# Hybrid block: bidirectional state-space scan, depthwise convolutions, gated feed-forward network

A Trainium2 kernel in Tile, and a series of changes to it. Each change is traced through the code, then its result is given.

The kernel normalises 1040 rows, projects them with weights split into a high and a low float32r part, and forms each product from three matmuls accumulated in PSUM. `load_w` stages raw weights through two `wraw` slots, and `next_w` keeps one weight pair fetched ahead. After the convolutions in `cv`, `backward` and the `Chunk` objects scan each of four groups in chunks of at most 128 tokens; `SEQ` interleaves the stages of the previous, current and next chunk with steps of a background generator that runs gate projections and the first output product. A chunk's gated output `y` is normalised per row, transposed and stored in `d_vn`, which `load_vn` later reads as a matmul operand. The framework orders engines by tile accesses and frees a slot when every access to its tile has finished; under `strict` the matmuls of the scan are also tied in program order.

## The inputs

The reference program's inputs, by name, type and shape:

~~~text
x: float32 [1, 1024, 1024]
meta_tokens: float32 [16, 1024]
norm_mix: float32 [1, 1024]
w_in: float32 [1, 1024, 9280]
conv_dw_w: float32 [1, 31, 1024]
conv_dw_b: float32 [1, 1024]
conv_ln_g: float32 [1, 1024]
conv_ln_b: float32 [1, 1024]
conv_out_w: float32 [1, 1024, 1024]
ssm_conv_w: float32 [1, 7, 3072]
ssm_conv_b: float32 [1, 3072]
dt_bias_f: float32 [1, 32]
dt_bias_b: float32 [1, 32]
a_log_f: float32 [1, 32]
a_log_b: float32 [1, 32]
ssm_d: float32 [1, 32]
ssm_norm_w: float32 [1, 2048]
ssm_out_w: float32 [1, 2048, 1024]
w_o: float32 [1, 1024, 1024]
norm_ffn: float32 [1, 1024]
w_gate: float32 [1, 1024, 2816]
w_up: float32 [1, 1024, 2816]
w_down: float32 [1, 2816, 1024]
norm_final: float32 [1024]
~~~

## The kernel

This version passes the check below. Parts that the changes do not touch are left out, as marked.

~~~python
from contextlib import ExitStack
from itertools import cycle
import concourse.bass as bass
import concourse.tile as tile
from concourse import mybir
from concourse._compat import with_exitstack
F32 = mybir.dt.float32
F32R = mybir.dt.float32r
AF = mybir.ActivationFunctionType
ALU = mybir.AluOpType
PSUM = bass.MemoryType.PSUM
DRAM = bass.MemoryType.DRAM
P = 128
D = 1024
KC = D // P
T = 1024
NM = 16
TT = T + NM
NTT = T // P
NCH = NTT + 1
DI = 2048
G = 4
HG = 8
HD = 64
CG = HG * HD
NH = G * HG
FF = 2816
NFF = FF // P
KCONF = 31
KSSM = 7
NPC = 6
HDN = 0
DCN = 3
PARTS = (2, 5)
SEQ = "LsDbS0O5t3e4b7eT1VCeM62b"
BGW = (0.15, 0.46, 0.29, 0.58, 1.05, 0.14, 0.62, 0.01)
BG0, BGI = 1.1, 4
ENG = dict(xw="g", xd="v", yy="g", ysz="v", sd="g")
BUFS = dict(xw=4, cc=3, vt=2, s_bl=2, gg=4, e=2, xt=2, btf=5)
LOA, LOB, LOC, LOD = "gg", "vv", "gv", "gv"
EPS = 1e-6
O_VAL, O_GATE, O_Z, O_XS, O_B, O_C, O_DT, O_GC, O_GS = 0, 1024, 2048, 4096, 6144, 6656, 7168, 7232, 8256
CH3 = ((0, 352), (352, 352), (704, 336))
HALF = ((0, 512), (512, 512))
def chunk_span(c):
    return (0, NM) if c == 0 else (NM + (c - 1) * P, P)
@with_exitstack
def tile_hybrid_block(
# ... lines 49 to 52 left out
    w_o, norm_ffn, w_gate, w_up, w_down, norm_final, out,
):
    nc = tc.nc
    V, S, GP, PE, SP = nc.vector, nc.scalar, nc.gpsimd, nc.tensor, nc.sync
    x = x[0]
    out = out[0]
    dram = ctx.enter_context(tc.tile_pool(name="dram", bufs=1, space=DRAM))
    const = ctx.enter_context(tc.tile_pool(name="const", bufs=1))
    wts = ctx.enter_context(tc.tile_pool(name="wts", bufs=2))
    lead = ctx.enter_context(tc.tile_pool(name="lead", bufs=1, side="right"))
    lead.tile([P, 8], F32, name="lead")
    small = ctx.enter_context(tc.tile_pool(name="small", bufs=4))
    d_x = [dram.tile([P, 4, TT], F32, name=f"d_x{g}") for g in range(G)]
    d_b = [dram.tile([P, TT], F32, name=f"d_b{g}") for g in range(G)]
    d_c = [dram.tile([P, TT], F32, name=f"d_c{g}") for g in range(G)]
    d_xt = [dram.tile([NCH, P, CG], F32, name=f"d_xt{g}") for g in range(G)]
    d_bt = [dram.tile([NCH, P, P], F32, name=f"d_bt{g}") for g in range(G)]
    d_sb = [dram.tile([NCH, P, CG], F32, name=f"d_sb{g}") for g in range(G)]
    d_sz = [dram.tile([NTT, P, CG], F32, name=f"d_sz{g}") for g in range(G)]
    d_vn = [dram.tile([P, 4, T], F32, name=f"d_vn{g}") for g in range(G)]
    d_gc = dram.tile([KC, P, T], F32, name="d_gc")
    d_gs = dram.tile([KC, P, T], F32, name="d_gs")
    d_cs = dram.tile([P, T], F32, name="d_cs")
    d_p = dram.tile([KC, P, T], F32, name="d_p")
    d_a = dram.tile([KC, P, T], F32, name="d_a")
    ones = const.tile([P, P], F32, name="ones")
    GP.memset(ones, 1.0)
    nhalf = const.tile([P, 16], F32, name="nhalf")
    GP.memset(nhalf, -0.5)
    ident = const.tile([P, P], F32, name="ident")
    m_le = const.tile([P, P], F32R, name="m_le")
    m_ge = const.tile([P, P], F32R, name="m_ge")
    ones_r = const.tile([P, P], F32R, name="ones_r")
    GP.memset(ones_r.bitcast(F32), 1.0)
    u_gt = const.tile([P, P], F32R, name="u_gt")
    u_lt = const.tile([P, P], F32R, name="u_lt")
    def mask(dst, src, mult, step, op):
        GP.affine_select(out=dst, in_=src, pattern=[[step, P]], compare_op=op, fill=0.0, base=0,
                         channel_multiplier=mult)
    mask(ident, ones, 1, -1, ALU.is_equal)
    mask(m_le, ones, -1, 1, ALU.is_ge)
    mask(m_ge, ones, 1, -1, ALU.is_ge)
    mask(u_gt, ones, 1, -1, ALU.is_gt)
    mask(u_lt, ones, -1, 1, ALU.is_gt)
    def rstd_of(dst, ss, n, scale):
        GP.tensor_scalar(out=dst, in0=ss, scalar1=scale, scalar2=EPS, op0=ALU.mult, op1=ALU.add)
        GP.tensor_tensor(out=dst, in0=dst, in1=nhalf[:n, : dst.shape[-1]], op=ALU.pow)
    plan = []
    ready = []
    def load_w(view, lo):
        a, b = view.shape[1], view.shape[2]
        wh = wts.tile([P, 2048], F32R, name="wh", tag="wh")
        wl = wts.tile([P, 2048], F32R, name="wl", tag="wl")
        h3 = wh[:, : a * b].rearrange("p (a b) -> p a b", b=b)
        l3 = wl[:, : a * b].rearrange("p (a b) -> p a b", b=b)
        st = a // 2
        for i in range(2):
            raw = wts.tile([P, 1024], F32, name="wraw", tag="wraw", bufs=2)
            r3 = raw[:, : st * b].rearrange("p (a b) -> p a b", b=b)
            SP.dma_start(out=r3, in_=view[:, i * st:(i + 1) * st, :])
            sl = slice(i * st, (i + 1) * st)
            S.copy(out=h3[:, sl], in_=r3)
            (V if lo[i] == "v" else GP).tensor_tensor(out=l3[:, sl], in0=r3, in1=h3[:, sl].bitcast(F32), op=ALU.subtract)
        return h3, l3
    def next_w(key):
        while plan and len(ready) < 2:
            k, view, lo = plan.pop(0)
            ready.append((k, load_w(view, lo)))
        k, w = ready.pop(0)
        assert k == key, (k, key)
        return w
    def wview(w, c0, n):
        return w[:, c0:c0 + n].rearrange("(k p) n -> p k n", p=P)
    w_in0 = w_in[0]
    def add_plan(key, w, c0, lo, n=256):
        plan.append((key, wview(w, c0, n), lo))
    add_plan("dt", w_in0, O_DT, "gg", P)
    add_plan("z0", w_in0, O_Z, "gg")
    add_plan("z1", w_in0, O_Z + 256, "gg")
    AP = [(k.rstrip("0123456789"), int(k[-1])) for k in
# ... lines 133 to 136 left out
    BGP = [(k, i) for i in range(4) for k in ("gc", "gs")]
    for k, i in BGP:
        add_plan(f"{k}{i}", w_in0, {"z": O_Z, "gc": O_GC, "gs": O_GS}[k] + 256 * i, LOB)
    for nm, w in (("s0", ssm_out_w[0][0:1024]), ("s1", ssm_out_w[0][1024:2048]), ("c", conv_out_w[0]), ("o", w_o[0])):
        for i in range(4):
            add_plan(f"{nm}{i}", w, 256 * i, LOB if nm == "s0" else LOC)
    def plan_down(i):
        plan.append((f"wd{i}", w_down[0][256 * i:256 * i + 256, :].rearrange("(k p) n -> p k n", p=P), LOD))
    for i in range(NFF // 2):
        add_plan(f"wg{i}", w_gate[0], 256 * i, LOD)
        add_plan(f"wu{i}", w_up[0], 256 * i, LOD)
        if i:
            plan_down(i - 1)
    plan_down(NFF // 2 - 1)
    last_mm = [None]
    strict = [False]
    def tie(mm):
        if strict[0]:
            tc.add_manual_dep(mm.ins, last_mm[0].ins.name,
                              mybir.DependencyInfo(mybir.DependencyClass.NoSync, mybir.DependencyReason.DATA),
                              reason="order")
        last_mm[0] = mm
    def matmul(out_, **kw):
        tie(PE.matmul(out_, **kw))
    def transpose(out_, in_, ident_):
        tie(PE.transpose(out_, in_, ident_))
    def mm3_parts(ps, wh, wl, oph, opl, parts):
        K = len(wh)
        for k in range(K):
            for i, (a, b) in enumerate(((wh[k], oph[k]), (wh[k], opl[k]), (wl[k], oph[k]))):
                matmul(ps, lhsT=a, rhs=b, start=(k == 0 and i == 0), stop=(k == K - 1 and i == 2))
            if k + 1 in parts:
                yield
    def mm3(*args):
        for _ in mm3_parts(*args, ()):
            pass
    NPR = 80
    pr = const.tile([P, NPR + 248 + 168], F32, name="pr")
    R_NM, R_NF, R_CB, R_LG, R_LB, R_SB, R_SN = 0, 8, 16, 24, 32, 40, 64
    R_CW, R_SW = NPR, NPR + 248
    dch = const.tile([P, 16], F32, name="dch")
    dtb = const.tile([2 * NH, 16], F32, name="dtb")[:, 0:1]
    psA_ctx = ExitStack()
    psA = psA_ctx.enter_context(tc.tile_pool(name="psA", bufs=1, space=PSUM))
    ps_now = [psA, dict(mm=6, tp=2)]
    def ps_mm():
        return ps_now[0].tile([P, 512], F32, name="mm", tag="mm", bufs=ps_now[1]["mm"])
    def ps_tp():
        return ps_now[0].tile([P, 512], F32, name="tp", tag="tp", bufs=ps_now[1]["tp"])
    def prm(r, i):
        return pr[:, r + i:r + i + 1]
    sc_ctx = ExitStack()
    sc = sc_ctx.enter_context(tc.tile_pool(name="ssd_const", bufs=1))
    hn_ctx = ExitStack()
    hnp = hn_ctx.enter_context(tc.tile_pool(name="hn", bufs=1, side="right"))
    hnh = [hnp.tile([P, TT], F32R, name=f"hnh{k}") for k in range(KC)]
    hnl = [hnp.tile([P, TT], F32R, name=f"hnl{k}") for k in range(KC)]
    def rms_stat(junk, src, n):
        ss = small.tile([P, 1], F32, name="ss")
        rs = small.tile([P, 1], F32, name="rs")
        S.activation(out=junk[:n], in_=src[:n], func=AF.Square, accum_out=ss[:n])
        rstd_of(rs[:n], ss[:n], n, 1.0 / D)
        return rs
    def rms_rows(dst, src, n):
        rs = rms_stat(dst, src, n)
        V.tensor_scalar(out=dst[:n], in0=src[:n], scalar1=rs[:n], scalar2=None, op0=ALU.mult)
    def proj(wh, wl, j, spans, ps_of=None):
        for t0, n in spans:
            ps = (ps_of or ps_mm)()
            yield from mm3_parts(ps[:, :n], [wh[:, k, j * P:(j + 1) * P] for k in range(KC)],
                                 [wl[:, k, j * P:(j + 1) * P] for k in range(KC)],
                                 [h[:, t0:t0 + n] for h in hnh], [h[:, t0:t0 + n] for h in hnl],
                                 PARTS if ps_of else ())
            yield t0, n, ps
    def z_block(b, pool, ps_of, pool_w=2):
        wh, wl = next_w(f"z{b}")
        for i in range(NTT):
# ... lines 214 to 219 left out
            zt = pool.tile([P, 512], F32, name="w512", tag="w512", bufs=pool_w)[:, :256]
# ... lines 221 to 224 left out
    dt = sc.tile([P, NCH, 2 * NH], F32, name="dt")
    adh = sc.tile([P, NCH, 2 * NH], F32R, name="adh")
    adl = sc.tile([P, NCH, 2 * NH], F32R, name="adl")
    ea = sc.tile([P, NCH, 2 * NH], F32, name="ea")
    wd = sc.tile([P, NCH, 2 * NH], F32, name="wd")
    dec = sc.tile([P, NCH, 2 * NH], F32, name="dec")
    F_, B_ = slice(0, NH), slice(NH, 2 * NH)
    dp_ctx = ExitStack()
    dp = dp_ctx.enter_context(tc.tile_pool(name="dtp", bufs=1))
    u = dp.tile([2 * NH, TT], F32, name="u")
    def dt_chain():
        adt = dp.tile([P, NCH, 2 * NH], F32, name="adt")
        al = dp.tile([P, 2 * NH], F32, name="al")
# ... lines 238 to 240 left out
        raw = dp.tile([P, NCH, 2 * NH], F32, name="raw")
# ... lines 242 to 250 left out
        q = dp.tile([P, NCH, 2 * NH], F32, name="q")
        z = dp.tile([P, NCH, 2 * NH], F32, name="zz")
        z2 = dp.tile([P, NCH, 2 * NH], F32, name="z2")
# ... lines 254 to 271 left out
    with tc.tile_pool(name="xload", bufs=2) as xl:
        xr = [xl.tile([P, D], F32, name=f"xr{c}", bufs=1) for c in range(NCH)]
        prow = xl
        def put_rows(name, n, parts, dst):
            t = prow.tile([P, P], F32, name=name, bufs=1)
            r = 0
            for ap in parts:
                SP.dma_start(out=t[r:r + ap.shape[0]], in_=ap)
                r += ap.shape[0]
            ps = ps_tp()
            PE.transpose(ps[:, :n], t[:n], ident[:n, :n])
            V.tensor_copy(out=pr[:, dst:dst + n], in_=ps[:, :n])
        def load_x(c):
            n = chunk_span(c)[1]
            SP.dma_start(out=xr[c][:n], in_=meta_tokens if c == 0 else x[(c - 1) * P:c * P])
# ... lines 287 to 297 left out
        def norm_cols(grp):
            xn = []
            for c in grp:
                n = chunk_span(c)[1]
                t = xl.tile([P, D], F32, name="xn", bufs=5)
# ... lines 303 to 315 left out
        def dt_proj(grp):
            g0 = chunk_span(grp[0])[0]
            w = sum(chunk_span(c)[1] for c in grp)
            for t0, n, ps in proj(*wdt, 0, ((g0, w),)):
                V.tensor_scalar(out=u[:, t0:t0 + n], in0=ps[:2 * NH, :n], scalar1=dtb, scalar2=None, op0=ALU.add)
# ... lines 321 to 349 left out
    def decays():
        def sums(dst, dsl, m):
            ps = ps_tp()
            for i, a_ in enumerate((adh, adl)):
                PE.matmul(ps[:, :NCH * NH], lhsT=m, rhs=a_[:, :, dsl], start=(i == 0), stop=(i == 1))
            S.activation(out=dst[:, :, dsl], in_=ps[:, :NCH * NH].rearrange("p (c h) -> p c h", h=NH), func=AF.Exp)
        sums(ea, F_, m_le)
        sums(ea, B_, m_ge)
        yield
        sums(wd, F_, u_gt)
        sums(wd, B_, u_lt)
        yield
        sums(dec, F_, ones_r)
        sums(dec, B_, ones_r)
        V.tensor_tensor(out=wd, in0=wd, in1=dt, op=ALU.mult)
        yield
    SPAN_R = ((NM, 512), (NM + 512, 512))
    psA_ctx.close()
    psB_ctx = ExitStack()
    psB = psB_ctx.enter_context(tc.tile_pool(name="psB", bufs=1, space=PSUM))
    ps_now[:] = [psB, dict(mm=4, tp=1)]
    cv_ctx = ExitStack()
    cv = cv_ctx.enter_context(tc.tile_pool(name="cv", bufs=2))
    csum = cv.tile([P, T], F32, name="csum", bufs=1)
    xps = [cv.tile([P, TT + 6], F32, name=f"xp{i}", bufs=1) for i in range(4)]
    aps = [cv.tile([P, TT + 15], F32, name=f"ap{i}", bufs=1) for i in range(3)]
    for t in xps:
        GP.memset(t[:, :3], 0.0)
        GP.memset(t[:, TT + 3:], 0.0)
    for t in aps:
        GP.memset(t[:, TT:], 0.0)
    rings = {"xp": cycle(xps), "ap": cycle(aps)}
    later = []
    def after(n, fn):
        later.append([n, fn])
    def tick():
        for e_ in later:
            e_[0] -= 1
        while later and later[0][0] <= 0:
            later.pop(0)[1]()
    def conv(out_, src, w, taps, n, bias, add=None):
        acc = psB.tile([P, 1536], F32, name="acc", tag="acc", bufs=1)[:, :n]
        sl = lambda k: src[:, taps[k]:taps[k] + n]
        if bias is None:
            V.tensor_scalar(out=acc, in0=sl(0), scalar1=w(0), scalar2=None, op0=ALU.mult)
        else:
            V.tensor_scalar(out=acc, in0=sl(0), scalar1=w(0), scalar2=bias, op0=ALU.mult, op1=ALU.add)
        for k in range(1, len(taps)):
            last = k == len(taps) - 1 and add is None
            V.scalar_tensor_tensor(out=out_ if last else acc, in0=sl(k), scalar=w(k), in1=acc,
# ... lines 400 to 403 left out
    def conf_gate(b):
        w = next_w(f"g{b}")
        for j in range(2):
            sg = cv.tile([P, TT], F32, name="sg", bufs=2)
            for t0, n, ps in proj(*w, j, CH3):
                S.activation(out=sg[:, t0:t0 + n], in_=ps[:, :n], func=AF.Sigmoid)
            sgs.append(sg)
            tick()
    def conf_val(b):
        w = next_w(f"v{b}")
        for j in range(2):
            sg = sgs.pop(0)
            ap = next(rings["ap"])
            for t0, n, ps in proj(*w, j, CH3):
                with tc.high_priority():
                    V.tensor_tensor(out=ap[:, t0:t0 + n], in0=ps[:, :n], in1=sg[:, t0:t0 + n], op=ALU.mult)
            conformer(2 * b + j, ap)
            tick()
    def conformer(i, ap):
        w = lambda k: pr[:, R_CW + k * 8 + i:R_CW + k * 8 + i + 1]
        part = None
        for k in range(KCONF - NPC, KCONF):
            src = ap[:, 1 + k:1 + k + T]
            t = cv.tile([P, T], F32, name="tap", bufs=4)
            if k < KCONF - 2:
                S.activation(out=t, in_=src, func=AF.Copy, scale=w(k))
            else:
                GP.tensor_scalar(out=t, in0=src, scalar1=w(k), scalar2=None, op0=ALU.mult)
            if part is not None:
                GP.tensor_tensor(out=t, in0=t, in1=part, op=ALU.add)
            part = t
        acc = cv.tile([P, T], F32, name="cacc", bufs=2)
        conv(acc, ap, w, list(range(1, 1 + KCONF - NPC)), T, prm(R_CB, i), add=part)
        def done():
            SP.dma_start(out=d_a[i], in_=acc)
            if i == 0:
                GP.tensor_copy(out=csum, in_=acc)
            else:
                GP.tensor_tensor(out=csum, in0=csum, in1=acc, op=ALU.add)
            if i == KC - 1:
                SP.dma_start(out=d_cs, in_=csum)
        after(6, done)
    def ssm_tile(t, w, j, dst):
        xp = next(rings["xp"])
        for t0, n, ps in proj(*w, j, CH3):
            S.copy(out=xp[:, 3 + t0:3 + t0 + n], in_=ps[:, :n])
        xa = cv.tile([P, TT], F32, name="xa", bufs=3)
        wk = lambda k: pr[:, R_SW + k * 24 + t:R_SW + k * 24 + t + 1]
        conv(xa, xp, wk, list(range(KSSM)), TT, None)
        def done():
            S.activation(out=xa, in_=xa, func=AF.Silu, bias=prm(R_SB, t))
            S.dma_start(out=dst, in_=xa)
        after(2, done)
        tick()
    def gate_block(key, b, dst, pool, ps_of, pool_w=2):
        w = next_w(f"{key}{b}")
        for j in range(2):
            for done in proj(*w, j, SPAN_R, ps_of):
                if done is None:
                    yield
                    continue
                t0, n, ps = done
                gt = pool.tile([P, 512], F32, name="w512", tag="w512", bufs=pool_w)
                S.copy(out=gt, in_=ps)
                SP.dma_start(out=dst[2 * b + j, :, t0 - NM:t0 - NM + n], in_=gt)
                yield
    def bc_block(b):
        w = next_w(f"bc{b}")
        for j in range(2):
            g = 2 * (b // 2) + j
            ssm_tile(16 + 4 * (b % 2) + g, w, j, (d_b, d_c)[b % 2][g])
    def xs_block(b):
        w = next_w(f"x{b}")
        for j in range(2):
            t = 2 * b + j
            ssm_tile(t, w, j, d_x[t // 4][:, t % 4, :])
    def z_in_turn(i):
        for n_, _ in enumerate(z_block(i, cv, ps_mm, 3)):
            if n_ % 4 == 3:
                tick()
# ... lines 484 to 493 left out
    psp = ctx.enter_context(tc.tile_pool(name="psp", bufs=1, space=PSUM))
    PSB = dict(mm=1, tp=2, yo=2, ss=1, yd=1, cb=1)
    ps_ring = cycle(("mm", "yo", "ss", "cb", "yo", "yd"))
    bg_ring = [cycle(("mm", "ss", "yd"))]
    def pb(tag):
        return psp.tile([P, 512], F32, name=tag, tag=tag, bufs=PSB[tag])
    def pc():
        return pb(next(ps_ring))
    sd_ctx = ExitStack()
    sd = sd_ctx.enter_context(tc.tile_pool(name="sd", bufs=2))
    opp_box = []
    def op_tile():
        h = opp_box[0].tile([P, 512], F32R, name="oph", tag="oph")
        l = opp_box[0].tile([P, 512], F32R, name="opl", tag="opl")
        return h, l
    def split(dst, src, lo_eng):
        S.copy(out=dst[0], in_=src)
        lo_eng.tensor_tensor(out=dst[1], in0=src, in1=dst[0].bitcast(F32), op=ALU.subtract)
    def load_vn(kh):
        op = []
        for hh in range(2):
            for k in range(KC):
                raw = wts.tile([P, 1024], F32, name="wraw", tag="wraw", bufs=2)[:, :512]
                SP.dma_start(out=raw, in_=d_vn[2 * kh + k // 4][:, k % 4, hh * 512:(hh + 1) * 512])
                h, l = op_tile()
                w = prm(R_SN, KC * kh + k)
                S.activation(out=h, in_=raw, func=AF.Copy, scale=w)
                V.scalar_tensor_tensor(out=l, in0=raw, scalar=w, in1=h.bitcast(F32), op0=ALU.mult, op1=ALU.subtract)
                op.append((h, l))
        return op
    def gemm(op, key, ps_of, parts=()):
        for b in range(4):
            wh, wl = next_w(f"{key}{b}")
            for hh in range(2):
                for j in range(2):
                    js = slice(j * P, (j + 1) * P)
                    ps = ps_of()
                    yield from mm3_parts(ps, [wh[:, k, js] for k in range(KC)], [wl[:, k, js] for k in range(KC)],
                                         [t[0] for t in op[hh * KC:(hh + 1) * KC]],
                                         [t[1] for t in op[hh * KC:(hh + 1) * KC]], parts)
                    yield 2 * b + j, hh, ps
    def background():
        for k, i in BGP:
            if k == "z":
                yield from z_block(i, sd, ps_bg, 2)
            else:
                yield from gate_block(k, i, d_gc if k == "gc" else d_gs, sd, ps_bg)
        hn_ctx.close()
        opp_box.append(ctx.enter_context(tc.tile_pool(name="ops", bufs=16, side="right")))
        op = load_vn(0)
        yield
        for done in gemm(op, "s0", ps_bg, PARTS):
            if done is None:
                yield
                continue
            i, hh, ps = done
            pt = sd.tile([P, 512], F32, name="w512", tag="w512", bufs=2)
            S.copy(out=pt, in_=ps)
            SP.dma_start(out=d_p[i, :, hh * 512:(hh + 1) * 512], in_=pt)
            yield
    ps_bg = lambda: pb(next(bg_ring[0]))
    bg = background()
    bg_acc = [0.0]
    strict[0] = True
    def step_bg(n):
        bg_acc[0] += n
        while bg_acc[0] >= 1:
            bg_acc[0] -= 1
            next(bg, None)
    def hbc(t, c, h0, nh, n, w):
        return t[:n, c, h0:h0 + nh].unsqueeze(2).broadcast_to([n, nh, w])
    v3 = lambda t, w=HD: t.rearrange("p (h w) -> p h w", w=w)
    def scaled_x(xt, c, h0, n):
        xw = sd.tile([P, CG], F32, name="xw", bufs=BUFS["xw"])
        (GP if ENG["xw"] == "g" else V).tensor_tensor(out=v3(xw[:n]), in0=v3(xt[:n]), in1=hbc(wd, c, h0, HG, n, HD), op=ALU.mult)
        return xw
    def split_over(t):
        h, l = sd.tile([P, CG], F32R, name="sbh", bufs=1), t.bitcast(F32R)
        S.copy(out=h, in_=t)
        V.tensor_tensor(out=l, in0=t, in1=h.bitcast(F32), op=ALU.subtract)
        return h, l
    def split_small(t):
        h, l = (sd.tile([P, P], F32R, name=n_, bufs=BUFS["cc"]) for n_ in ("cch", "ccl"))
        S.copy(out=h, in_=t)
        V.tensor_tensor(out=l, in0=t, in1=h.bitcast(F32), op=ALU.subtract)
        return h, l
    def state_step(s_old, bt, xw, c, h0, n, name):
        st = pb("yo")
        matmul(st, lhsT=bt[:n], rhs=xw[:n], start=True, stop=True)
        s_new = sd.tile([P, CG], F32, name=name)
        if s_old is None:
            V.tensor_copy(out=s_new, in_=st)
        else:
            (GP if ENG["sd"] == "g" else V).tensor_tensor(out=v3(s_new), in0=v3(s_old), in1=hbc(dec, c, h0, HG, P, HD), op=ALU.mult)
            V.tensor_tensor(out=s_new, in0=s_new, in1=st, op=ALU.add)
        return s_new
    def backward(g):
        hb = NH + g * HG
        s_b = None
        for c in range(NCH - 1, -1, -1):
            t0, n = chunk_span(c)
            xc = sd.tile([P, 4, P], F32, name="xc", bufs=3)
            SP.dma_start(out=xc[:, :, :n], in_=d_x[g][:, :, t0:t0 + n])
            bc = sd.tile([P, P], F32, name="bc")
# ... lines 598 to 601 left out
            xt = sd.tile([P, CG], F32, name="xt", bufs=BUFS["xt"])
# ... lines 603 to 607 left out
            bt = sd.tile([P, P], F32, name="bt", bufs=BUFS["btf"])
# ... lines 609 to 618 left out
    def first_state(g):
        xt = sd.tile([P, CG], F32, name="xt", bufs=BUFS["xt"])
        SP.dma_start(out=xt[:NM], in_=d_xt[g][0, :NM])
        bt = sd.tile([P, P], F32, name="bt", bufs=BUFS["btf"])
        SP.dma_start(out=bt[:NM], in_=d_bt[g][0, :NM])
        xw = scaled_x(xt, 0, g * HG, NM)
        def go():
            state[g] = state_step(None, bt, xw, 0, g * HG, NM, "s_f")
        return go
    class Chunk:
        def __init__(self, g, c):
            self.g, self.c = g, c
            self.hf, self.hb = g * HG, NH + g * HG
        def sel(self, dst, src, h0, back):
            GP.affine_select(out=dst, in_=hbc(src, self.c, h0, 4, P, P), pattern=[[0, 4], [-1 if back else 1, P]],
                             compare_op=ALU.is_ge, fill=0.0, base=0, channel_multiplier=1 if back else -1)
        def load(self):
            g, c = self.g, self.c
            self.first = first_state(g) if c == 1 else None
            t0 = chunk_span(c)[0]
            self.xt = sd.tile([P, CG], F32, name="xt", bufs=BUFS["xt"])
            SP.dma_start(out=self.xt, in_=d_xt[g][c])
            self.bt = sd.tile([P, P], F32, name="bt", bufs=BUFS["btf"])
            SP.dma_start(out=self.bt, in_=d_bt[g][c])
            bc = sd.tile([P, P], F32, name="bc")
            SP.dma_start(out=bc, in_=d_b[g][:, t0:t0 + P])
            self.cc = sd.tile([P, P], F32, name="cc", bufs=3)
            SP.dma_start(out=self.cc, in_=d_c[g][:, t0:t0 + P])
            ps = pb("cb")
            matmul(ps[:, :P], lhsT=bc, rhs=self.cc, start=True, stop=True)
            self.cbf, self.cbb = ps[:, P:2 * P], ps[:, 2 * P:3 * P]
            V.tensor_tensor(out=self.cbf, in0=ps[:, :P], in1=m_le.bitcast(F32), op=ALU.mult)
            V.tensor_tensor(out=self.cbb, in0=ps[:, :P], in1=m_ge.bitcast(F32), op=ALU.mult)
            self.e, self.gg = [], []
            self.weigh(0)
            self.ccs = split_small(self.cc)
        def weigh(self, h4):
            gg = sd.tile([P, 4, P], F32, name="gg", bufs=BUFS["gg"])
            hs_ = lambda h0, h: dt[:, self.c, h0 + h4 + h:h0 + h4 + h + 1]
            for h in range(4):
                S.activation(out=gg[:, h], in_=self.cbf, func=AF.Copy, scale=hs_(self.hf, h))
            for h in range(4):
                V.scalar_tensor_tensor(out=gg[:, h], in0=self.cbb, scalar=hs_(self.hb, h), in1=gg[:, h],
                                       op0=ALU.mult, op1=ALU.add)
            self.gg.append(gg)
        def select(self, h4):
            self.sels = []
            if h4:
                self.weigh(h4)
            for src in (adh, adl):
                for back in (0, 1):
                    s_ = sd.tile([P, 4, P], F32R, name="sel", bufs=4)
                    self.sel(s_, src.bitcast(F32), (self.hb if back else self.hf) + h4, back)
                    self.sels.append(s_)
        def scores(self, h4):
            ss = pb("ss")
            for q_, s_ in enumerate(self.sels):
                matmul(ss, lhsT=(u_gt, u_lt)[q_ % 2], rhs=s_.rearrange("p h l -> p (h l)"),
                          start=(q_ == 0), stop=(q_ == 3))
            e = sd.tile([P, 4, P], F32, name="e", bufs=BUFS["e"])
            S.activation(out=e.rearrange("p h l -> p (h l)"), in_=ss, func=AF.Exp)
            V.tensor_tensor(out=e, in0=e, in1=self.gg[h4 // 4], op=ALU.mult)
            self.e.append(e)
        def outputs(self):
            g, c = self.g, self.c
            if self.first:
                self.first()
            t0 = chunk_span(c)[0]
            xc = sd.tile([P, 4, P], F32, name="xc", bufs=3)
            SP.dma_start(out=xc, in_=d_x[g][:, :, t0:t0 + P])
            self.sz = sd.tile([P, CG], F32, name="sz")
            SP.dma_start(out=self.sz, in_=d_sz[g][c - 1])
            if c < NCH - 1:
                s_bl = sd.tile([P, CG], F32, name="s_bl", bufs=BUFS["s_bl"])
                SP.dma_start(out=s_bl, in_=d_sb[g][c])
            if c < NCH - 1:
                self.xw = scaled_x(self.xt, c, self.hf, P)
                s_bl = split_over(s_bl)
            yd = pb("yd")
            for h in range(HG):
                matmul(yd[(h % 2) * HD:(h % 2 + 1) * HD, (h // 2) * P:(h // 2 + 1) * P],
                          lhsT=self.xt[:, h * HD:(h + 1) * HD], rhs=self.e[h // 4][:, h % 4, :], start=True, stop=True)
            self.ydt = xc
            (GP if ENG["xd"] == "g" else V).tensor_tensor(out=xc, in0=xc, in1=dch[:, 4 * g:4 * g + 4].unsqueeze(2).broadcast_to([P, 4, P]), op=ALU.mult)
            V.tensor_tensor(out=self.ydt, in0=yd.rearrange("p (a l) -> p a l", l=P), in1=xc, op=ALU.add)
            self.s_bl = s_bl if c < NCH - 1 else None
        def off_diag(self):
            g, c, s_bl = self.g, self.c, self.s_bl
            self.y = sd.tile([P, CG], F32, name="y", bufs=3)
            yo = pb("yo")
            matmul(yo, lhsT=self.cc, rhs=state[g], start=True, stop=True)
            V.tensor_tensor(out=v3(self.y), in0=v3(yo), in1=hbc(ea, c, self.hf, HG, P, HD), op=ALU.mult)
            if c < NCH - 1:
                yo = pb("yo")
                for q_, (i, j) in enumerate(((0, 0), (0, 1), (1, 0))):
                    matmul(yo, lhsT=self.ccs[i], rhs=s_bl[j], start=(q_ == 0), stop=(q_ == 2))
                y2 = sd.tile([P, CG], F32, name="y2", tag="vt", bufs=BUFS["vt"])
                V.tensor_tensor(out=v3(y2), in0=v3(yo), in1=hbc(ea, c, self.hb, HG, P, HD), op=ALU.mult)
                (GP if ENG["yy"] == "g" else V).tensor_tensor(out=self.y, in0=self.y, in1=y2, op=ALU.add)
        def carry(self):
            if self.c < NCH - 1:
                state[self.g] = state_step(state[self.g], self.bt, self.xw, self.c, self.hf, P, "s_f")
        def norm(self):
            ydk = pb("tp")
            for j in range(4):
                transpose(ydk[:, j * P:(j + 1) * P], self.ydt[:, j], ident)
            V.tensor_tensor(out=self.y, in0=ydk, in1=self.y, op=ALU.add)
            (GP if ENG["ysz"] == "g" else V).tensor_tensor(out=self.y, in0=self.y, in1=self.sz, op=ALU.mult)
            s1 = small.tile([P, 1], F32, name="ss")
            rs = small.tile([P, 1], F32, name="rs")
            S.activation(out=self.sz, in_=self.y, func=AF.Square, accum_out=s1)
            rstd_of(rs, s1, P, 1.0 / CG)
            S.activation(out=self.y, in_=self.y, func=AF.Copy, scale=rs)
        def store(self):
            g, i = self.g, self.c - 1
            vps = pb("tp")
            for j in range(4):
                transpose(vps[:, j * P:(j + 1) * P], self.y[:, j * P:(j + 1) * P], ident)
            vt = sd.tile([P, 4, P], F32, name="vt", tag="vt", bufs=BUFS["vt"])
            S.copy(out=vt, in_=vps.rearrange("p (a l) -> p a l", l=P))
            SP.dma_start(out=d_vn[g][:, :, i * P:(i + 1) * P], in_=vt)
    step_bg(BGI)
    for n_, _ in enumerate(backward(0)):
        if n_ == 3 * NCH - 9:
            bg_ring[0] = cycle(("mm",))
        step_bg(BG0)
    chunks = [Chunk(g, c) for g in range(G) for c in range(1, NCH)]
    NCK = len(chunks)
# ... lines 747 to 753 left out
    for f in range(NCK + 1):
        cur = chunks[f] if f < NCK else None
        nxt = chunks[f + 1] if f + 1 < NCK else None
        old = chunks[f - 1] if f else None
        if f % NTT == 0:
            nb = backward(f // NTT + 1) if f // NTT + 1 < G else iter(())
        ahead = lambda: next(nb, None)
        extra = ahead if f % NTT < 2 else (lambda: None)
        work = dict(
            L=lambda: nxt and nxt.load(), s=lambda: nxt and nxt.select(0), S=lambda: nxt and nxt.scores(0),
            t=lambda: nxt and nxt.select(4), T=lambda: nxt and nxt.scores(4),
            D=lambda: cur and cur.outputs(), O=lambda: cur and cur.off_diag(), C=lambda: cur and cur.carry(),
            M=lambda: cur and cur.norm(), V=lambda: old and old.store(), b=ahead, e=extra)
        for k in SEQ:
            if k in work:
                work[k]()
            else:
                step_bg(BGW[int(k)])
    bg_ring[0] = cycle(("mm", "ss", "yd", "cb"))
    step_bg(1000)
    strict[0] = False
    sd_ctx.close()
    sc_ctx.close()
    mg_ctx = ExitStack()
    mg = mg_ctx.enter_context(tc.tile_pool(name="mg", bufs=2))
    part = [mg.tile([P, T], F32, name=f"part{i}", bufs=1) for i in range(KC)]
    def gate(src, i, ts):
        gt = mg.tile([P, 512], F32, name="mgt", bufs=3)
        SP.dma_start(out=gt, in_=src[i, :, ts])
        S.activation(out=gt, in_=gt, func=AF.Sigmoid)
        return gt
    def halves(hh):
        return slice(hh * 512, hh * 512 + 512)
    ln = {}
    def ln_load(hh):
        cs = mg.tile([P, 512], F32, name="lcs", bufs=2)
        SP.dma_start(out=cs, in_=d_cs[:, halves(hh)])
        ln[hh] = (cs,)
    def ln_center(hh):
# ... lines 793 to 797 left out
        mean = mg.tile([P, 512], F32, name="mean", bufs=1)
        S.activation(out=mean, in_=ps, func=AF.Copy, scale=1.0 / D)
        ca = []
        for i in range(KC):
            t = mg.tile([P, 512], F32, name="lnt", bufs=16)
            SP.dma_start(out=t, in_=d_a[i, :, ts])
            V.tensor_tensor(out=t, in0=t, in1=mean, op=ALU.subtract)
            sq = mg.tile([P, 512], F32, name="sq", bufs=2)
# ... lines 806 to 812 left out
    def ln_stats(hh):
        cs = ln[hh][0]
        ps2 = pb("tp")
        for m in range(4):
            PE.matmul(ps2[:, m:m + 1], lhsT=cs[:, m * P:(m + 1) * P], rhs=ones[:, 0:1], start=True, stop=True)
        ss = small.tile([P, 4], F32, name="lnss")
        V.tensor_copy(out=ss, in_=ps2[:, :4])
        rs = small.tile([P, 4], F32, name="lnrs")
        rstd_of(rs, ss, P, 1.0 / D)
        ln[hh] += (rs,)
    def ln_apply(hh):
        _, ca, rs = ln[hh]
        ps3 = pb("tp")
        for m in range(4):
            PE.matmul(ps3[:, m * P:(m + 1) * P], lhsT=rs[:, m:m + 1].broadcast_to([P, P]), rhs=ident,
                      start=True, stop=True)
        for i in range(KC):
            V.tensor_tensor(out=ca[i], in0=ca[i], in1=ps3, op=ALU.mult)
            S.activation(out=ca[i], in_=ca[i], func=AF.Silu, scale=prm(R_LG, i), bias=prm(R_LB, i))
    def ln_split(hh):
        res = []
        for t in ln[hh][1]:
            o = op_tile()
            split(o, t, V)
            res.append(o)
        return res
    LN_STEPS = {1: (ln_load, 0), 2: (ln_center, 0), 3: (ln_load, 1), 4: (ln_center, 1), 5: (ln_stats, 0), 7: (ln_apply, 0), 9: (ln_stats, 1), 15: (ln_apply, 1)}
    op = load_vn(1)
    for n_, (i, hh, ps) in enumerate(gemm(op, "s1", pc)):
        ts = halves(hh)
        gt = gate(d_gs, i, ts)
        p0 = mg.tile([P, 512], F32, name="p0", bufs=2)
# ... lines 845 to 856 left out
    for hh in range(2):
        for i in range(KC):
            t = op_tile()
            split(t, part[i][:, halves(hh)], V)
            mop.append(t)
    mg_ctx.close()
    hsp = ctx.enter_context(tc.tile_pool(name="hs", bufs=1))
    hs = [hsp.tile([P, D], F32, name=f"hs{i}") for i in range(NTT)]
# ... lines 865 to 868 left out
    ffp = ctx.enter_context(tc.tile_pool(name="ffp", bufs=2))
    def row_tile():
        return ffp.tile([P, D], F32, name="act", tag="act", bufs=8)
    todo = []
    def norm2_rows(i, added):
        if i:
            with tc.issue_after(added.ins):
                V.tensor_scalar(out=xn[i - 1][0], in0=hs[i - 1], scalar1=xn[i - 1][1], scalar2=None, op0=ALU.mult)
        if i < NTT:
            t = row_tile()
            xn[i] = t, rms_stat(t, hs[i], P)
    def norm2_cols(half, k):
        ps = pb("tp")
        for i in range(4):
            PE.transpose(ps[:, i * P:(i + 1) * P], xn[4 * half + i][0][:, k * P:(k + 1) * P], ident)
        hi, lo = h2[half * KC + k] = op_tile()
        S.activation(out=hi, in_=ps, func=AF.Copy, scale=prm(R_NF, k))
        V.scalar_tensor_tensor(out=lo, in0=ps, scalar=prm(R_NF, k), in1=hi.bitcast(F32),
                               op0=ALU.mult, op1=ALU.subtract)
# ... lines 888 to 907 left out
    def gate_up(s):
        res = [[row_tile().bitcast(F32R) for _ in range(2)] for _ in range(2)]
        sgs = []
        for key in ("wg", "wu"):
            wh, wl = next_w(f"{key}{s}")
            for hh in range(2):
                ts = halves(hh)
                for j in range(2):
# ... lines 916 to 924 left out
                    if key == "wg":
                        sg = ffp.tile([P, 512], F32, name="fsg", bufs=6)
# ... lines 927 to 948 left out
    nf = ffp.tile([P, D], F32, name="nf", bufs=1)
    SP.dma_start(out=nf, in_=norm_final.unsqueeze(0).broadcast_to([P, D]))
    sums, late = {}, []
    def final_norm(i, ts, added):
        ss = sums[i, ts.start] = small.tile([P, 1], F32, name="ss")
        o = ffp.tile([P, 512], F32, name="fsg", bufs=6)
        S.activation(out=o, in_=hs[i][:, ts], func=AF.Square, accum_out=ss)
        last = i == NTT - 1
        if last:
            if ts.start == 0:
                sums[i] = wts.tile([P, D], F32, name="wraw", tag="wraw", bufs=2)
# ... lines 960 to 962 left out
        rs = small.tile([P, 1], F32, name="rs")
# ... lines 964 to 986 left out
_INS = ['x', 'meta_tokens', 'norm_mix', 'w_in', 'conv_dw_w', 'conv_dw_b', 'conv_ln_g', 'conv_ln_b', 'conv_out_w',
        'ssm_conv_w', 'ssm_conv_b', 'dt_bias_f', 'dt_bias_b', 'a_log_f', 'a_log_b', 'ssm_d', 'ssm_norm_w', 'ssm_out_w',
        'w_o', 'norm_ffn', 'w_gate', 'w_up', 'w_down', 'norm_final']
_OUTS = [((1, 1024, 1024), 'float32')]
def kernel(**inputs):
# ... lines 992 to 998 left out
    for name in _INS:
        a = _np.ascontiguousarray(inputs[name])
        arrays[f"in_{name}_dram"] = a
        args.append(nc.dram_tensor(f"in_{name}_dram", a.shape, _mybir.dt.from_np(a.dtype), kind="ExternalInput").ap())
    for i, (shape, dtype) in enumerate(_OUTS):
        dt = _mybir.dt.from_np(_np.dtype(dtype))
        args.append(nc.dram_tensor(f"out_{i}_dram", shape, dt, kind="ExternalOutput").ap())
# ... lines 1006 to 1011 left out
~~~

## The check

Each version is built for the chip and then run in the instruction-level simulator with its race detector on. The run must end, and the outputs must be finite and agree with the reference within bounds. A version can fail by a data race (a PSUM bank conflict among them), a semaphore race, a deadlock, NaN or inf, wrong values, a read of memory that it has not written, or a refusal by the build. The simulator fills memory that was never written with NaN and refuses most reads of bytes that still belong to an earlier tile. Tile gives a tile its slot at its first write; tiles of one tag take their slots in the order in which the code first writes them, while other ready work may be reordered; a deadlock over slots is found when the kernel is built.

## Change 1, to the kernel above

~~~diff
--- before.py
+++ after.py
@@ -32,7 +32,7 @@
 HDN = 0
 DCN = 3
 PARTS = (2, 5)
-SEQ = "LsDbS0O5t3e4b7eT1VCeM62b"
+SEQ = "LsDbS0NO5t3e4Pb7eT1VCeM62b"
 BGW = (0.15, 0.46, 0.29, 0.58, 1.05, 0.14, 0.62, 0.01)
 BG0, BGI = 1.1, 4
 ENG = dict(xw="g", xd="v", yy="g", ysz="v", sd="g")
@@ -53,7 +53,21 @@
     w_o, norm_ffn, w_gate, w_up, w_down, norm_final, out,
 ):
     nc = tc.nc
-    V, S, GP, PE, SP = nc.vector, nc.scalar, nc.gpsimd, nc.tensor, nc.sync
+    strict = [False]
+    def follow(ins, last):
+        if strict[0] and last[0] is not None:
+            tc.add_manual_dep(ins.ins, last[0].ins.name,
+                              mybir.DependencyInfo(mybir.DependencyClass.NoSync, mybir.DependencyReason.DATA),
+                              reason="order")
+        last[0] = ins
+        return ins
+    class InOrder:
+        def __init__(self, eng):
+            self.eng, self.last = eng, [None]
+        def __getattr__(self, name):
+            op = getattr(self.eng, name)
+            return lambda *a, **k: follow(op(*a, **k), self.last)
+    V, S, GP, PE, SP = InOrder(nc.vector), InOrder(nc.scalar), nc.gpsimd, nc.tensor, nc.sync
     x = x[0]
     out = out[0]
     dram = ctx.enter_context(tc.tile_pool(name="dram", bufs=1, space=DRAM))
@@ -99,6 +113,7 @@
         GP.tensor_tensor(out=dst, in0=dst, in1=nhalf[:n, : dst.shape[-1]], op=ALU.pow)
     plan = []
     ready = []
+    unsplit = []
     def load_w(view, lo):
         a, b = view.shape[1], view.shape[2]
         wh = wts.tile([P, 2048], F32R, name="wh", tag="wh")
@@ -110,11 +125,21 @@
             raw = wts.tile([P, 1024], F32, name="wraw", tag="wraw", bufs=2)
             r3 = raw[:, : st * b].rearrange("p (a b) -> p a b", b=b)
             SP.dma_start(out=r3, in_=view[:, i * st:(i + 1) * st, :])
-            sl = slice(i * st, (i + 1) * st)
-            S.copy(out=h3[:, sl], in_=r3)
-            (V if lo[i] == "v" else GP).tensor_tensor(out=l3[:, sl], in0=r3, in1=h3[:, sl].bitcast(F32), op=ALU.subtract)
+            def split_w(r3=r3, sl=slice(i * st, (i + 1) * st), eng=V if lo[i] == "v" else GP):
+                S.copy(out=h3[:, sl], in_=r3)
+                eng.tensor_tensor(out=l3[:, sl], in0=r3, in1=h3[:, sl].bitcast(F32), op=ALU.subtract)
+            if strict[0]:
+                unsplit.append([3 + 2 * i, split_w])
+            else:
+                split_w()
         return h3, l3
+    def split_due(n):
+        for e_ in unsplit:
+            e_[0] -= n
+        while unsplit and unsplit[0][0] <= 0:
+            unsplit.pop(0)[1]()
     def next_w(key):
+        split_due(1000)
         while plan and len(ready) < 2:
             k, view, lo = plan.pop(0)
             ready.append((k, load_w(view, lo)))
@@ -149,17 +174,10 @@
             plan_down(i - 1)
     plan_down(NFF // 2 - 1)
     last_mm = [None]
-    strict = [False]
-    def tie(mm):
-        if strict[0]:
-            tc.add_manual_dep(mm.ins, last_mm[0].ins.name,
-                              mybir.DependencyInfo(mybir.DependencyClass.NoSync, mybir.DependencyReason.DATA),
-                              reason="order")
-        last_mm[0] = mm
     def matmul(out_, **kw):
-        tie(PE.matmul(out_, **kw))
+        follow(PE.matmul(out_, **kw), last_mm)
     def transpose(out_, in_, ident_):
-        tie(PE.transpose(out_, in_, ident_))
+        follow(PE.transpose(out_, in_, ident_), last_mm)
     def mm3_parts(ps, wh, wl, oph, opl, parts):
         K = len(wh)
         for k in range(K):
@@ -353,13 +371,9 @@
             for i, a_ in enumerate((adh, adl)):
                 PE.matmul(ps[:, :NCH * NH], lhsT=m, rhs=a_[:, :, dsl], start=(i == 0), stop=(i == 1))
             S.activation(out=dst[:, :, dsl], in_=ps[:, :NCH * NH].rearrange("p (c h) -> p c h", h=NH), func=AF.Exp)
-        sums(ea, F_, m_le)
-        sums(ea, B_, m_ge)
-        yield
-        sums(wd, F_, u_gt)
-        sums(wd, B_, u_lt)
-        yield
-        sums(dec, F_, ones_r)
+        for dst, dsl, m in ((ea, F_, m_le), (ea, B_, m_ge), (wd, F_, u_gt), (wd, B_, u_lt), (dec, F_, ones_r)):
+            sums(dst, dsl, m)
+            yield
         sums(dec, B_, ones_r)
         V.tensor_tensor(out=wd, in0=wd, in1=dt, op=ALU.mult)
         yield
@@ -372,7 +386,7 @@
     cv = cv_ctx.enter_context(tc.tile_pool(name="cv", bufs=2))
     csum = cv.tile([P, T], F32, name="csum", bufs=1)
     xps = [cv.tile([P, TT + 6], F32, name=f"xp{i}", bufs=1) for i in range(4)]
-    aps = [cv.tile([P, TT + 15], F32, name=f"ap{i}", bufs=1) for i in range(3)]
+    aps = [cv.tile([P, TT + 15], F32, name=f"ap{i}", bufs=1) for i in range(2)]
     for t in xps:
         GP.memset(t[:, :3], 0.0)
         GP.memset(t[:, TT + 3:], 0.0)
@@ -424,7 +438,7 @@
         part = None
         for k in range(KCONF - NPC, KCONF):
             src = ap[:, 1 + k:1 + k + T]
-            t = cv.tile([P, T], F32, name="tap", bufs=4)
+            t = cv.tile([P, T], F32, name="tap", bufs=5)
             if k < KCONF - 2:
                 S.activation(out=t, in_=src, func=AF.Copy, scale=w(k))
             else:
@@ -718,17 +732,19 @@
         def carry(self):
             if self.c < NCH - 1:
                 state[self.g] = state_step(state[self.g], self.bt, self.xw, self.c, self.hf, P, "s_f")
-        def norm(self):
+        def gated(self):
             ydk = pb("tp")
             for j in range(4):
                 transpose(ydk[:, j * P:(j + 1) * P], self.ydt[:, j], ident)
             V.tensor_tensor(out=self.y, in0=ydk, in1=self.y, op=ALU.add)
             (GP if ENG["ysz"] == "g" else V).tensor_tensor(out=self.y, in0=self.y, in1=self.sz, op=ALU.mult)
+        def squares(self):
             s1 = small.tile([P, 1], F32, name="ss")
-            rs = small.tile([P, 1], F32, name="rs")
+            self.rs = small.tile([P, 1], F32, name="rs")
             S.activation(out=self.sz, in_=self.y, func=AF.Square, accum_out=s1)
-            rstd_of(rs, s1, P, 1.0 / CG)
-            S.activation(out=self.y, in_=self.y, func=AF.Copy, scale=rs)
+            rstd_of(self.rs, s1, P, 1.0 / CG)
+        def scale(self):
+            S.activation(out=self.y, in_=self.y, func=AF.Copy, scale=self.rs)
         def store(self):
             g, i = self.g, self.c - 1
             vps = pb("tp")
@@ -763,7 +779,8 @@
             L=lambda: nxt and nxt.load(), s=lambda: nxt and nxt.select(0), S=lambda: nxt and nxt.scores(0),
             t=lambda: nxt and nxt.select(4), T=lambda: nxt and nxt.scores(4),
             D=lambda: cur and cur.outputs(), O=lambda: cur and cur.off_diag(), C=lambda: cur and cur.carry(),
-            M=lambda: cur and cur.norm(), V=lambda: old and old.store(), b=ahead, e=extra)
+            M=lambda: cur and cur.gated(), N=lambda: old and old.squares(), P=lambda: old and old.scale(),
+            V=lambda: old and old.store(), b=ahead, e=extra)
         for k in SEQ:
             if k in work:
                 work[k]()
~~~

The change chains Vector and Scalar instructions in program order under `strict`, defers the weight splits to the next `next_w`, divides `norm` into `gated`, `squares` and `scale`, and adjusts `decays`, `aps` and `tap`. Two things are to be checked: whether two `sz` slots suffice until `squares` has run, and whether each `wraw` slot that `load_vn(0)` takes is freed by splits issued before it.

`self.sz = sd.tile([P, CG], F32, name="sz")` takes the pool's `bufs=2`. `D` of iteration f first writes chunk f's `sz`, `M` reads it, and `N` of iteration f+1 touches it last. In `SEQ` the next `D` stands before that `N`, so two tiles are live; the `D` after that stands behind it. Two slots suffice.

Under `strict`, `load_w` files both `split_w` in `unsplit`, and only `split_due(1000)` in `next_w` runs them. The last `next_w` before `load_vn(0)` asks for `gs3` and prefetches `s00`, whose two `raw` tiles fill both `wraw` slots. The next call comes from `gemm`, behind all 16 passes of `load_vn(0)`.

The first DMA of `load_vn(0)` needs one of those slots. A slot goes free only after `S.copy(out=h3[:, sl], in_=r3)`. `follow` chains that copy behind `S.activation(out=h, in_=raw, func=AF.Copy, scale=w)`, issued earlier on Scalar, and the activation reads what the waiting DMA writes. With two of two slots held, the circle is closed.

Verdict: it deadlocks.

Result: the version deadlocked.

~~~text
DeadlockException: Deadlock detected!
Tile wraw_10622 (needed by I-10623, InstDMACopy from kernel.py::531) is waiting for a slot of tag 'wraw' (without tag= or offset=, a tile's tag is its name) of pool 'wts' (bufs=2); all of that tag's slots are held by wraw_9909, wraw_9911.
Tile bc_10843 (needed by I-10844, InstDMACopy from kernel.py::612) is waiting for a slot of tag 'bc' (without tag= or offset=, a tile's tag is its name) of pool 'sd' (bufs=2); all of that tag's slots are held by bc_10567, bc_10790.
Tile xc_10997 (needed by I-10998, InstDMACopy from kernel.py::702) is waiting for a slot of tag 'xc' (without tag= or offset=, a tile's tag is its name) of pool 'sd' (bufs=3); all of that tag's slots are held by xc_10543, xc_10819, xc_10841.
[cut]
~~~

## Change 2, to the kernel above

~~~diff
--- before.py
+++ after.py
@@ -32,7 +32,7 @@
 HDN = 0
 DCN = 3
 PARTS = (2, 5)
-SEQ = "LsDbS0O5t3e4b7eT1VCeM62b"
+SEQ = "LsDbS0NO5t3e4Pb7eT1VCeM62b"
 BGW = (0.15, 0.46, 0.29, 0.58, 1.05, 0.14, 0.62, 0.01)
 BG0, BGI = 1.1, 4
 ENG = dict(xw="g", xd="v", yy="g", ysz="v", sd="g")
@@ -372,7 +372,7 @@
     cv = cv_ctx.enter_context(tc.tile_pool(name="cv", bufs=2))
     csum = cv.tile([P, T], F32, name="csum", bufs=1)
     xps = [cv.tile([P, TT + 6], F32, name=f"xp{i}", bufs=1) for i in range(4)]
-    aps = [cv.tile([P, TT + 15], F32, name=f"ap{i}", bufs=1) for i in range(3)]
+    aps = [cv.tile([P, TT + 15], F32, name=f"ap{i}", bufs=1) for i in range(2)]
     for t in xps:
         GP.memset(t[:, :3], 0.0)
         GP.memset(t[:, TT + 3:], 0.0)
@@ -424,7 +424,7 @@
         part = None
         for k in range(KCONF - NPC, KCONF):
             src = ap[:, 1 + k:1 + k + T]
-            t = cv.tile([P, T], F32, name="tap", bufs=4)
+            t = cv.tile([P, T], F32, name="tap", bufs=5)
             if k < KCONF - 2:
                 S.activation(out=t, in_=src, func=AF.Copy, scale=w(k))
             else:
@@ -686,7 +686,7 @@
             t0 = chunk_span(c)[0]
             xc = sd.tile([P, 4, P], F32, name="xc", bufs=3)
             SP.dma_start(out=xc, in_=d_x[g][:, :, t0:t0 + P])
-            self.sz = sd.tile([P, CG], F32, name="sz")
+            self.sz = sd.tile([P, CG], F32, name="sz", bufs=3)
             SP.dma_start(out=self.sz, in_=d_sz[g][c - 1])
             if c < NCH - 1:
                 s_bl = sd.tile([P, CG], F32, name="s_bl", bufs=BUFS["s_bl"])
@@ -718,17 +718,19 @@
         def carry(self):
             if self.c < NCH - 1:
                 state[self.g] = state_step(state[self.g], self.bt, self.xw, self.c, self.hf, P, "s_f")
-        def norm(self):
+        def gated(self):
             ydk = pb("tp")
             for j in range(4):
                 transpose(ydk[:, j * P:(j + 1) * P], self.ydt[:, j], ident)
             V.tensor_tensor(out=self.y, in0=ydk, in1=self.y, op=ALU.add)
             (GP if ENG["ysz"] == "g" else V).tensor_tensor(out=self.y, in0=self.y, in1=self.sz, op=ALU.mult)
+        def squares(self):
             s1 = small.tile([P, 1], F32, name="ss")
-            rs = small.tile([P, 1], F32, name="rs")
+            self.rs = small.tile([P, 1], F32, name="rs")
             S.activation(out=self.sz, in_=self.y, func=AF.Square, accum_out=s1)
-            rstd_of(rs, s1, P, 1.0 / CG)
-            S.activation(out=self.y, in_=self.y, func=AF.Copy, scale=rs)
+            rstd_of(self.rs, s1, P, 1.0 / CG)
+        def scale(self):
+            S.activation(out=self.y, in_=self.y, func=AF.Copy, scale=self.rs)
         def store(self):
             g, i = self.g, self.c - 1
             vps = pb("tp")
@@ -763,7 +765,8 @@
             L=lambda: nxt and nxt.load(), s=lambda: nxt and nxt.select(0), S=lambda: nxt and nxt.scores(0),
             t=lambda: nxt and nxt.select(4), T=lambda: nxt and nxt.scores(4),
             D=lambda: cur and cur.outputs(), O=lambda: cur and cur.off_diag(), C=lambda: cur and cur.carry(),
-            M=lambda: cur and cur.norm(), V=lambda: old and old.store(), b=ahead, e=extra)
+            M=lambda: cur and cur.gated(), N=lambda: old and old.squares(), P=lambda: old and old.scale(),
+            V=lambda: old and old.store(), b=ahead, e=extra)
         for k in SEQ:
             if k in work:
                 work[k]()
~~~

The change divides `norm` into `gated`, `squares` and `scale`, moves the last two into the next iteration of the chunk loop, gives `sz` three buffers, and sets `aps` to two and `tap` to five. Two things are to be checked: whether `sd` with a third `sz` fits in SBUF beside the other open pools, and whether `sz` and `y` of `old` stay intact until `squares`, `scale` and `store` have used them.

Beside `sd` stand `const` (5.6 KiB per partition), `wts` (two each of `wh` and `wl` at 8 KiB and `wraw` at 4: 40), `ssd_const` (six tiles of 9 * 64 floats: 13.5), `hn` (16 tiles of 1040 floats: 65; `ops`, which follows it, takes 64) and under 1 KiB in `small` and `lead`. That is about 125 of the 208 KiB that the Trainium skill's SBUF page calls usable. The printed tags of `sd`, with `sz` at 6 KiB, sum to 76; a two-slot state tag for `s_b` of `backward` makes 80. The remaining 83 hold it. `cv` trades an `ap` of 4220 bytes for a `tap` of 4096.

`N`, `P` and `V` act on `old` in that order: `squares` reads `y` and overwrites `sz`, `scale` multiplies `y` by `self.rs`, `store` transposes `y`. The same iteration writes one new `sz`, at `D` before `N`, and one new `y`, at `O` between `N` and `P`. Each tag has three slots and two live tiles; the tile three back had its last use two iterations earlier. `range(NCK + 1)` gives the last chunk its turn as `old`.

Verdict: it passes the check.

Result: the version passed the check.

## Change 3, on top of change 2

This one passes the check and is taken as given; later changes start from it.

~~~diff
--- before.py
+++ after.py
@@ -353,13 +353,9 @@
             for i, a_ in enumerate((adh, adl)):
                 PE.matmul(ps[:, :NCH * NH], lhsT=m, rhs=a_[:, :, dsl], start=(i == 0), stop=(i == 1))
             S.activation(out=dst[:, :, dsl], in_=ps[:, :NCH * NH].rearrange("p (c h) -> p c h", h=NH), func=AF.Exp)
-        sums(ea, F_, m_le)
-        sums(ea, B_, m_ge)
-        yield
-        sums(wd, F_, u_gt)
-        sums(wd, B_, u_lt)
-        yield
-        sums(dec, F_, ones_r)
+        for dst, dsl, m in ((ea, F_, m_le), (ea, B_, m_ge), (wd, F_, u_gt), (wd, B_, u_lt), (dec, F_, ones_r)):
+            sums(dst, dsl, m)
+            yield
         sums(dec, B_, ones_r)
         V.tensor_tensor(out=wd, in0=wd, in1=dt, op=ALU.mult)
         yield
@@ -372,7 +368,7 @@
     cv = cv_ctx.enter_context(tc.tile_pool(name="cv", bufs=2))
     csum = cv.tile([P, T], F32, name="csum", bufs=1)
     xps = [cv.tile([P, TT + 6], F32, name=f"xp{i}", bufs=1) for i in range(4)]
-    aps = [cv.tile([P, TT + 15], F32, name=f"ap{i}", bufs=1) for i in range(2)]
+    aps = [cv.tile([P, TT + 15], F32, name=f"ap{i}", bufs=1) for i in range(3)]
     for t in xps:
         GP.memset(t[:, :3], 0.0)
         GP.memset(t[:, TT + 3:], 0.0)
@@ -424,7 +420,7 @@
         part = None
         for k in range(KCONF - NPC, KCONF):
             src = ap[:, 1 + k:1 + k + T]
-            t = cv.tile([P, T], F32, name="tap", bufs=5)
+            t = cv.tile([P, T], F32, name="tap", bufs=4)
             if k < KCONF - 2:
                 S.activation(out=t, in_=src, func=AF.Copy, scale=w(k))
             else:
~~~

## Change 4, on top of change 3

~~~diff
--- before.py
+++ after.py
@@ -53,7 +53,21 @@
     w_o, norm_ffn, w_gate, w_up, w_down, norm_final, out,
 ):
     nc = tc.nc
-    V, S, GP, PE, SP = nc.vector, nc.scalar, nc.gpsimd, nc.tensor, nc.sync
+    strict = [False]
+    def follow(ins, last):
+        if strict[0] and last[0] is not None:
+            tc.add_manual_dep(ins.ins, last[0].ins.name,
+                              mybir.DependencyInfo(mybir.DependencyClass.NoSync, mybir.DependencyReason.DATA),
+                              reason="order")
+        last[0] = ins
+        return ins
+    class InOrder:
+        def __init__(self, eng):
+            self.eng, self.last = eng, [None]
+        def __getattr__(self, name):
+            op = getattr(self.eng, name)
+            return lambda *a, **k: follow(op(*a, **k), self.last)
+    V, S, GP, PE, SP = InOrder(nc.vector), InOrder(nc.scalar), nc.gpsimd, nc.tensor, nc.sync
     x = x[0]
     out = out[0]
     dram = ctx.enter_context(tc.tile_pool(name="dram", bufs=1, space=DRAM))
@@ -99,6 +113,7 @@
         GP.tensor_tensor(out=dst, in0=dst, in1=nhalf[:n, : dst.shape[-1]], op=ALU.pow)
     plan = []
     ready = []
+    unsplit = []
     def load_w(view, lo):
         a, b = view.shape[1], view.shape[2]
         wh = wts.tile([P, 2048], F32R, name="wh", tag="wh")
@@ -110,11 +125,21 @@
             raw = wts.tile([P, 1024], F32, name="wraw", tag="wraw", bufs=2)
             r3 = raw[:, : st * b].rearrange("p (a b) -> p a b", b=b)
             SP.dma_start(out=r3, in_=view[:, i * st:(i + 1) * st, :])
-            sl = slice(i * st, (i + 1) * st)
-            S.copy(out=h3[:, sl], in_=r3)
-            (V if lo[i] == "v" else GP).tensor_tensor(out=l3[:, sl], in0=r3, in1=h3[:, sl].bitcast(F32), op=ALU.subtract)
+            def split_w(r3=r3, sl=slice(i * st, (i + 1) * st), eng=V if lo[i] == "v" else GP):
+                S.copy(out=h3[:, sl], in_=r3)
+                eng.tensor_tensor(out=l3[:, sl], in0=r3, in1=h3[:, sl].bitcast(F32), op=ALU.subtract)
+            if strict[0]:
+                unsplit.append([3 + 2 * i, split_w])
+            else:
+                split_w()
         return h3, l3
+    def split_due(n):
+        for e_ in unsplit:
+            e_[0] -= n
+        while unsplit and unsplit[0][0] <= 0:
+            unsplit.pop(0)[1]()
     def next_w(key):
+        split_due(1000)
         while plan and len(ready) < 2:
             k, view, lo = plan.pop(0)
             ready.append((k, load_w(view, lo)))
@@ -149,17 +174,10 @@
             plan_down(i - 1)
     plan_down(NFF // 2 - 1)
     last_mm = [None]
-    strict = [False]
-    def tie(mm):
-        if strict[0]:
-            tc.add_manual_dep(mm.ins, last_mm[0].ins.name,
-                              mybir.DependencyInfo(mybir.DependencyClass.NoSync, mybir.DependencyReason.DATA),
-                              reason="order")
-        last_mm[0] = mm
     def matmul(out_, **kw):
-        tie(PE.matmul(out_, **kw))
+        follow(PE.matmul(out_, **kw), last_mm)
     def transpose(out_, in_, ident_):
-        tie(PE.transpose(out_, in_, ident_))
+        follow(PE.transpose(out_, in_, ident_), last_mm)
     def mm3_parts(ps, wh, wl, oph, opl, parts):
         K = len(wh)
         for k in range(K):
@@ -368,7 +386,7 @@
     cv = cv_ctx.enter_context(tc.tile_pool(name="cv", bufs=2))
     csum = cv.tile([P, T], F32, name="csum", bufs=1)
     xps = [cv.tile([P, TT + 6], F32, name=f"xp{i}", bufs=1) for i in range(4)]
-    aps = [cv.tile([P, TT + 15], F32, name=f"ap{i}", bufs=1) for i in range(3)]
+    aps = [cv.tile([P, TT + 15], F32, name=f"ap{i}", bufs=1) for i in range(2)]
     for t in xps:
         GP.memset(t[:, :3], 0.0)
         GP.memset(t[:, TT + 3:], 0.0)
@@ -420,7 +438,7 @@
         part = None
         for k in range(KCONF - NPC, KCONF):
             src = ap[:, 1 + k:1 + k + T]
-            t = cv.tile([P, T], F32, name="tap", bufs=4)
+            t = cv.tile([P, T], F32, name="tap", bufs=5)
             if k < KCONF - 2:
                 S.activation(out=t, in_=src, func=AF.Copy, scale=w(k))
             else:
@@ -506,17 +524,20 @@
         S.copy(out=dst[0], in_=src)
         lo_eng.tensor_tensor(out=dst[1], in0=src, in1=dst[0].bitcast(F32), op=ALU.subtract)
     def load_vn(kh):
-        op = []
+        op, fills = [], []
         for hh in range(2):
             for k in range(KC):
-                raw = wts.tile([P, 1024], F32, name="wraw", tag="wraw", bufs=2)[:, :512]
-                SP.dma_start(out=raw, in_=d_vn[2 * kh + k // 4][:, k % 4, hh * 512:(hh + 1) * 512])
-                h, l = op_tile()
-                w = prm(R_SN, KC * kh + k)
-                S.activation(out=h, in_=raw, func=AF.Copy, scale=w)
-                V.scalar_tensor_tensor(out=l, in0=raw, scalar=w, in1=h.bitcast(F32), op0=ALU.mult, op1=ALU.subtract)
-                op.append((h, l))
-        return op
+                def fill(hh=hh, k=k, i=len(op)):
+                    raw = wts.tile([P, 1024], F32, name="wraw", tag="wraw", bufs=2)[:, :512]
+                    SP.dma_start(out=raw, in_=d_vn[2 * kh + k // 4][:, k % 4, hh * 512:(hh + 1) * 512])
+                    h, l = op[i]
+                    w = prm(R_SN, KC * kh + k)
+                    S.activation(out=h, in_=raw, func=AF.Copy, scale=w)
+                    V.scalar_tensor_tensor(out=l, in0=raw, scalar=w, in1=h.bitcast(F32), op0=ALU.mult,
+                                           op1=ALU.subtract)
+                op.append(op_tile())
+                fills.append(fill)
+        return op, fills
     def gemm(op, key, ps_of, parts=()):
         for b in range(4):
             wh, wl = next_w(f"{key}{b}")
@@ -536,9 +557,15 @@
                 yield from gate_block(k, i, d_gc if k == "gc" else d_gs, sd, ps_bg)
         hn_ctx.close()
         opp_box.append(ctx.enter_context(tc.tile_pool(name="ops", bufs=16, side="right")))
-        op = load_vn(0)
+        op, fills = load_vn(0)
         yield
+        def fill3():
+            for _ in range(3):
+                if fills:
+                    fills.pop(0)()
+        fill3()
         for done in gemm(op, "s0", ps_bg, PARTS):
+            fill3()
             if done is None:
                 yield
                 continue
@@ -556,6 +583,7 @@
         while bg_acc[0] >= 1:
             bg_acc[0] -= 1
             next(bg, None)
+            split_due(1)
     def hbc(t, c, h0, nh, n, w):
         return t[:n, c, h0:h0 + nh].unsqueeze(2).broadcast_to([n, nh, w])
     v3 = lambda t, w=HD: t.rearrange("p (h w) -> p h w", w=w)
@@ -836,7 +864,9 @@
             res.append(o)
         return res
     LN_STEPS = {1: (ln_load, 0), 2: (ln_center, 0), 3: (ln_load, 1), 4: (ln_center, 1), 5: (ln_stats, 0), 7: (ln_apply, 0), 9: (ln_stats, 1), 15: (ln_apply, 1)}
-    op = load_vn(1)
+    op, fills = load_vn(1)
+    for fill in fills:
+        fill()
     for n_, (i, hh, ps) in enumerate(gemm(op, "s1", pc)):
         ts = halves(hh)
         gt = gate(d_gs, i, ts)
~~~

The change chains Vector and Scalar instructions in program order under `strict`, defers weight splits by a countdown, resizes `aps` and `tap`, and spreads the fills of `load_vn(0)` over the `s0` steps of `gemm`. Two things are to be checked: whether each `op[i]` is filled before `gemm` reads it, and whether every `wraw` slot that `fill` takes is released by a split issued earlier.

`load_vn(0)` makes 16 tile pairs and lists 16 fills without issuing them, and the `fill3()` ahead of the loop issues fills 0 to 2. `gemm` reads `op` in the order of `k` and yields after `k` = 1, after `k` = 4 and after the product; each yield issues three more. Fills 3 to 5 precede `k` = 2, fills 6 to 8 precede `k` = 5, and all 16 precede `hh` = 1. Every `op[i]` is filled before its read.

`gemm` opens with `next_w` for `s00`, which prefetches `s01`. The two `raw` tiles of `s01` take both `wraw` slots, and its splits are filed with counts 3 and 5. Six matmuls later the first yield reaches `fill3()` inside the same `next(bg, None)`; `split_due(1)` runs only after that call returns.

Fill 3's DMA needs a slot that `s01` holds. The slot goes free after `S.copy(out=h3[:, sl], in_=r3)`, which is issued later, so `follow` chains it behind fill 3's `S.activation(out=h, in_=raw, func=AF.Copy, scale=w)`. That activation waits for the DMA. With two of two slots held, nothing in the circle can start.

Verdict: it deadlocks.

Result: the version deadlocked.

~~~text
DeadlockException: Deadlock detected!
Tile xc_11001 (needed by I-11002, InstDMACopy from kernel.py::712) is waiting for a slot of tag 'xc' (without tag= or offset=, a tile's tag is its name) of pool 'sd' (bufs=3); all of that tag's slots are held by xc_10547, xc_10791, xc_10813.
Tile cc_11164 (needed by I-11165, InstDMACopy from kernel.py::670) is waiting for a slot of tag 'cc' (without tag= or offset=, a tile's tag is its name) of pool 'sd' (bufs=3); all of that tag's slots are held by cc_10520, cc_10764, cc_10974.
Tile sz_11193 (needed by I-11194, InstDMACopy from kernel.py::714) is waiting for a slot of tag 'sz' (without tag= or offset=, a tile's tag is its name) of pool 'sd' (bufs=3); all of that tag's slots are held by sz_10549, sz_10793, sz_11003.
[cut]
~~~
